# A change to a kernel

A Trainium2 kernel in Tile. Each change is traced through the code before it is run; then its result is given, and at the end why.

## The inputs

From the reference program:

~~~python
D_MODEL = 1024
BATCH = 1
SEQ = 1024
DEPTH = 1
N_Q_HEADS = 8
N_KV_HEADS = 2
HEAD_DIM = 64
WINDOW = 128
ATTN_BLOCK = WINDOW
ROPE_THETA = 10000.0
MLSTM_HEADS = 4
MLSTM_HEAD_DIM = 128
MLSTM_CHUNK = 64
CONV_WIDTH = 4
D_FF = -(-8 * D_MODEL // (3 * 256)) * 256
NORM_EPS = 1e-6
ATTN_Q_WIDTH = N_Q_HEADS * HEAD_DIM
ATTN_KV_WIDTH = N_KV_HEADS * HEAD_DIM
MLSTM_WIDTH = MLSTM_HEADS * MLSTM_HEAD_DIM
IN_SPLIT_SIZES = (ATTN_Q_WIDTH, ATTN_KV_WIDTH, ATTN_KV_WIDTH,
                  MLSTM_WIDTH, MLSTM_WIDTH, MLSTM_WIDTH, MLSTM_WIDTH,
                  MLSTM_HEADS, MLSTM_HEADS, D_MODEL, D_MODEL)
IN_WIDTH = sum(IN_SPLIT_SIZES)
RET_HEADS = 8
DSA_HEADS = 8
RET_WIDTH = RET_HEADS * HEAD_DIM
DSA_WIDTH = DSA_HEADS * HEAD_DIM
MIX_WIDTH = RET_WIDTH + DSA_WIDTH
IDX_HEADS = 8
IDX_DIM = 64
TOPK_MAX = 256
RET_CHUNK = 128
Q_BLOCK = 128
D_FF_2 = 2816
CONV_WIDTH_2 = 3
EPS = 1e-6
_drawn_inputs = setup_inputs
def setup_inputs(seed=0):
    out = dict(first_inputs(seed))
    for name, value in second_inputs(seed + 1).items():
        if name != "x":
            out[name + "_2"] = value
    return out
def setup_inputs(seed=0):
    import zlib
    import numpy as np
    out = dict(_drawn_inputs(seed))
    spreads = {}
    factors = {'conv_b': 8.0,
     'attn_sinks': 7.722,
     'mix_norm_post_2': 4.027,
     'ffn_norm_pre_2': 3.753,
     'ffn_norm_post_2': 5.511,
     'conv_b_2': 7.57}
    for name, (base, spread) in spreads.items():
        noise = np.random.default_rng([zlib.crc32(name.encode()), seed]).standard_normal(out[name].shape)
        drawn = base * np.exp(spread * noise) if base else spread * noise
        out[name] = __import__('jax').numpy.asarray(drawn.astype(out[name].dtype))
    for name, factor in factors.items():
        out[name] = (out[name] * factor).astype(out[name].dtype)
    return out
~~~

## The kernel

This version passes the check below. Parts that the changes do not touch are left out, as marked.

~~~python
import itertools
import math
from contextlib import ExitStack
import numpy as np
import concourse.bass as bass
from concourse import mybir
F32 = mybir.dt.float32
F32R = mybir.dt.float32r
BF16 = mybir.dt.bfloat16
I32 = mybir.dt.int32
AF = mybir.ActivationFunctionType
ALU = mybir.AluOpType
AX = mybir.AxisListType
P = 128
S = 1024
D = 1024
NT = S // P
KT = D // P
NF = 22
EPS = 1e-6
HALF = 512
# ... lines 22 to 26 left out
C_NORMW = C_CONVB + 8
C_GPREM = C_NORMW + 4
NCOLS = C_GPREM + 8
# ... lines 30 to 42 left out
def pipeline(n, stages):
    for step in range(n + len(stages) - 1):
        for k in reversed(range(len(stages))):
            if stages[k] and 0 <= step - k < n:
                stages[k](step - k)
class Steps:
    def __init__(self):
        self.now, self.due, self.quota = 0, {}, 0.0
    def at(self, lag, fn, early=False):
        self.due.setdefault((self.now + lag, early), []).append(fn)
    def run(self, early=False):
        for fn in self.due.pop((self.now, early), []):
            fn()
class Builder:
    def __init__(self, tc, I, out, dbg=None):
        self.tc, self.nc, self.I, self.out, self.dbg = tc, tc.nc, I, out, dbg or {}
    def pool(self, es, name, bufs=1, space=None):
        kw = dict(name=name, bufs=bufs, reuse_waits="tile")
        if space is not None:
            kw["space"] = space
        return es.enter_context(self.tc.tile_pool(**kw))
    def setup(self, es):
        nc = self.nc
        self.split_engine = nc.vector
        self.big = self.pool(es, "big", 3)
        self.wp = self.pool(es, "wp")
        self.cp = self.pool(es, "cp")
        self.rows = self.pool(es, "rows", 3)
        self.psp = es.enter_context(self.tc.tile_pool(name="psp", bufs=8, space=bass.MemoryType.PSUM))
        self.dram = es.enter_context(self.tc.tile_pool(name="dram", bufs=1, space=bass.MemoryType.DRAM))
        self.ident = self.cp.tile([P, P], F32, name="ident")
        nc.sync.dma_start(self.ident, self.I["ident"])
        self.cols = self.cp.tile([P, NCOLS], F32, name="cols")
        nc.sync.dma_start(self.cols, self.I["cols"])
        self.shift_f = self.cp.tile([P, KT], F32, name="shift_f")
        self.ones = self.cp.tile([P, P], F32, name="ones")
        nc.vector.memset(self.ones, 1.0)
        self.ccol = self.cp.tile([P, KT], F32, name="ccol")
# ... lines 81 to 86 stand in the diff
        return self.psp.tile([P, 512], F32, tag="pd", bufs=4, name="pd")
    def bigtile(self, shape, dt):
        return self.big.tile(shape, dt, tag="big", name="big")
    def weights(self, src, n=2048, dst=None):
        nc = self.nc
        raw = self.wp.tile([P, n], F32, tag="raw", bufs=1, name="raw")
        nc.sync.dma_start(raw, src)
        hi = dst([P, n]) if dst else self.wp.tile([P, n], F32R, tag="whi", bufs=2, name="whi")
        nc.scalar.activation(hi, raw, AF.Copy)
        lo = dst([P, n]) if dst else self.wp.tile([P, n], F32R, tag="wlo", bufs=2, name="wlo")
        self.split_engine.tensor_tensor(out=lo, in0=raw, in1=hi.bitcast(F32), op=ALU.subtract)
        return hi, lo
    def mm3(self, ps, lh, ll, rh, rl, start, stop):
        mm = self.nc.tensor.matmul
        mm(ps, lh, rh, start=start, stop=False)
        mm(ps, lh, rl, start=False, stop=False)
        mm(ps, ll, rh, start=False, stop=stop)
    def row(self, src):
        t = self.rows.tile([P, D], F32, tag="row", name="row")
        self.nc.sync.dma_start(t, src.partition_broadcast(P))
        return t
    def rstd(self, pool, ssum, n, width, eps=EPS):
        nc = self.nc
        v = pool.tile([P, width], F32, tag="rs_v", bufs=8, name="rs_v")
        nc.vector.tensor_scalar(v, ssum, 1.0 / n, eps, op0=ALU.mult, op1=ALU.add)
        r = pool.tile([P, width], F32, tag="rs_r", bufs=8, name="rs_r")
        nc.gpsimd.tensor_tensor(out=r, in0=v, in1=self.mhalf[:, :width], op=ALU.pow)
        return r
    def norm_rows(self, pool, x, xn, arow):
        nc = self.nc
        junk = pool.tile([P, D], BF16, tag="junk", bufs=1, name="junk")
        ss = pool.tile([P, 1], F32, tag="ss", bufs=8, name="ss")
        nc.scalar.activation(junk, x, AF.Square, accum_out=ss)
        r = self.rstd(pool, ss, D, 1)
        nc.vector.scalar_tensor_tensor(xn, x, r, arow, op0=ALU.mult, op1=ALU.mult)
    def transpose_split(self, x, c0, tbl, big, kt0, nkt, shift=None):
        nc = self.nc
        for g in range(0, nkt, 4):
# ... lines 125 to 128 left out
            src = ps[:, : n * P].rearrange("p (k t) -> p k t", k=n)
            hi = big[:, 0, kt0 + g : kt0 + g + n, tbl * P : (tbl + 1) * P]
# ... lines 131 to 139 left out
    def out_proj(self, pool, bigs, unit0, x_src, x_dst, grow, arow, shift, w0):
# ... lines 141 to 144 left out
        def part(u, w, tb):
# ... lines 146 to 148 left out
            junk = pool.tile([P, D], BF16, tag="junk", bufs=1, name="junk")
            nc.scalar.activation(junk[:, :256], ps[:, :256], AF.Square, accum_out=sss[:, tb, u : u + 1])
        def finish(tb):
            xin = pool.tile([P, D], F32, tag="xin", bufs=2, name="xin")
            nc.sync.dma_start(xin, x_src[tb * P : (tb + 1) * P, :])
            ss = pool.tile([P, 1], F32, tag="ss1", bufs=8, name="ss1")
# ... lines 155 to 159 left out
        def turn(tb):
            if tb % 4 == 0:
                nxt.append(self.bigtile([P, 2, KT, HALF], F32R))
            self.transpose_split(mix[:, tb, :], 0, tb % 4, nxt[-1], 0, KT, shift)
# ... lines 164 to 173 left out
    def ffn(self, pool, bigs, unit_gu, unit_dn, conv, x_src, x_dst, grow, arow):
        nc = self.nc
        acc = None
        nxt = []
        if True:
# ... lines 179 to 182 left out
                wh, wl = self.weights(self.I["wu"][unit_gu + f], dst=hid_tile if f == 0 else None)
# ... lines 184 to 221 left out
            def down(gs):
                nonlocal acc
                ws = [self.weights(self.I["wu"][unit_dn + g]) for g in gs]
                if acc is None:
                    acc = self.bigtile([P, NT, D], F32)
                for tb in range(NT):
                    tok = slice(tb * P, (tb + 1) * P)
# ... lines 229 to 245 left out
            def finish(tb):
                a = acc[:, tb, :]
                if arow is None:
                    if tb == 0:
                        nxt.append(self.bigtile([P, NT, D], F32))
                    xin = nxt[0][:, tb, :]
                else:
                    xin = pool.tile([P, D], F32, tag="xin", bufs=2, name="xin")
                nc.sync.dma_start(xin, x_src[tb * P : (tb + 1) * P, :])
                ss = pool.tile([P, 1], F32, tag="ss1", bufs=8, name="ss1")
                junk = pool.tile([P, D], BF16, tag="junk", bufs=1, name="junk")
# ... lines 257 to 259 left out
                nc.vector.scalar_tensor_tensor(xin, a, r, xin, op0=ALU.mult, op1=ALU.add)
                nc.sync.dma_start(x_dst[tb * P : (tb + 1) * P, :], xin)
                if arow is not None:
                    self.norm_rows(pool, xin, a, arow)
            def turn(tb):
                if tb % 4 == 0:
                    nxt.append(self.bigtile([P, 2, KT, HALF], F32R))
                self.transpose_split(acc[:, tb, :], 0, tb % 4, nxt[-1], 0, KT)
# ... lines 268 to 274 left out
                    gate_up(ready)
                    ready += 1
                if ready < NF and len(groups) == NF // 2 or ready < NF - 3:
                    gate_up(ready)
                    ready += 1
                down(gs)
            if arow is not None:
# ... lines 282 to 296 stand in the diff
        g = (R_GPOSTM, None, R_GPREF, R_GPOSTF)[j]
        c0 = D * (2 + j)
        acc = tile()
        nc.gpsimd.memset(acc, 0.0)
        nc.sync.dma_start(acc[0:1, :], self.I["b_ada"][:, c0 : c0 + D])
        raws = []
        for k in range(KT + 1):
            if k < KT:
                raws.append(tile())
                nc.sync.dma_start(raws[k], self.I["w_ada"][k * P : (k + 1) * P, c0 : c0 + D])
            if k:
                nc.vector.scalar_tensor_tensor(acc, raws[k - 1], self.ccol[:, k - 1 : k], acc, op0=ALU.mult, op1=ALU.add)
                yield
        if g is None:
            ps = self.pd()
            for k in range(KT):
                nc.tensor.matmul(ps[:, k : k + 1], acc[:, k * P : (k + 1) * P], self.ones[:, 0:1], start=True, stop=True)
            nc.scalar.activation(self.shift_f, ps[:, :KT], AF.Copy)
            return
        gv = tile()
        nc.sync.dma_start(gv[0:1, :], self.I["rowvecs"][g : g + 1, :])
        for c in range(2):
            cs = slice(c * 512, (c + 1) * 512)
            ps = self.pd()
            nc.tensor.matmul(ps, self.ones, acc[:, cs], start=True, stop=True)
# ... lines 322 to 372 stand in the diff
        for k in range(KT):
            w = slice(k * n, (k + 1) * n)
            self.mm3(ps[:, :n], big[:, 0, k, tok], big[:, 1, k, tok], wh[:, w], wl[:, w], k == 0, k == KT - 1)
        return ps
    def feat_major(self, bigs, h, wh, wl, j, n=256):
        ps = self.pd()
        for k in range(KT):
# ... lines 380 to 396 stand in the diff
            steps.at(lag, lambda i=i: piece(i), early=True)
        return w
    def t1k(self, name):
        return self.mx.tile([P, 256], F32, tag="t1k", bufs=self.rings[0], name=name)
    def t2k(self, name, dt=F32):
        return self.mx.tile([P, 512], dt, tag="t2k", bufs=self.rings[1], name=name)
    def rotate(self, src, heads, tb):
# ... lines 404 to 407 left out
        sv, av, bv = (x.rearrange("p (h d) -> p h d", d=64) for x in (src, a, b))
        nc.vector.tensor_tensor(out=av, in0=sv, in1=cos[:, None, :].to_broadcast([P, heads, 64]), op=ALU.mult)
        for o, i in ((0, 32), (32, 0)):
            nc.vector.tensor_tensor(
                out=bv[:, :, o : o + 32], in0=sv[:, :, i : i + 32],
                in1=sin[:, None, o : o + 32].to_broadcast([P, heads, 32]), op=ALU.mult)
        nc.gpsimd.tensor_tensor(out=a, in0=a, in1=b, op=ALU.add)
        return a
    def split_keys(self, k, st):
        nc = self.nc
        v = st.rearrange("p (h v e d) -> p h v e d", h=2, v=2, e=2)
        for h in range(2):
            sb = k[:, None, h * 64 : (h + 1) * 64].to_broadcast([P, 2, 64])
            nc.scalar.activation(v[:, h, 0], sb, AF.Copy)
            nc.gpsimd.tensor_tensor(out=v[:, h, 1], in0=sb, in1=v[:, h, 0].bitcast(F32), op=ALU.subtract)
    def stack_keys(self, st, dsts, tb):
        nc = self.nc
        ps = self.ps()
        for i in range(4):
            nc.tensor.transpose(ps[:, i * P : (i + 1) * P], st[:, i * P : (i + 1) * P].bitcast(F32), self.ident)
        for h, dst in enumerate(dsts):
            nc.scalar.activation(
                dst[:, :, tb * P : (tb + 1) * P], ps[:, h * 256 : (h + 1) * 256].rearrange("p (v t) -> p v t", t=P), AF.Copy)
    def split_heads(self, src):
        nc = self.nc
        st = self.t2k("qs", F32R)
        v = st.rearrange("p (h v d) -> p h v d", h=4, v=2)
        sv = src.rearrange("p (h d) -> p h d", d=64)
        nc.scalar.activation(v[:, :, 0, :], sv, AF.Copy)
        nc.gpsimd.tensor_tensor(out=v[:, :, 1, :], in0=sv, in1=v[:, :, 0, :].bitcast(F32), op=ALU.subtract)
        return st
    def stack_heads(self, st, dst):
        nc = self.nc
        ps = self.ps()
# ... lines 442 to 455 stand in the diff
            out=r, in0=pos[:, :, None].to_broadcast([P, NT, 32]), in1=inv[:, None, :].to_broadcast([P, NT, 32]), op=ALU.mult)
        for scale in (4096.0, 1.0):
            nc.vector.tensor_scalar(k, r, 1.0 / (2 * math.pi * scale), MAGIC, op0=ALU.mult, op1=ALU.add)
            nc.vector.tensor_scalar(k, k, MAGIC, None, op0=ALU.subtract)
            for piece in TWO_PI:
                nc.vector.scalar_tensor_tensor(r, k, -piece * scale, r, op0=ALU.mult, op1=ALU.add)
        cs = self.rows.tile([P, 2, NT, 64], F32, tag="row", name="cs1")
        cos, sin = cs[:, 0], cs[:, 1]
        lim = 3.1415925
        c = tmp.tile([P, NT, 32], F32, name="rc")
        nc.vector.tensor_scalar(c, r, math.pi / 2, None, op0=ALU.add)
        nc.vector.tensor_scalar(k, c, math.pi, -2 * math.pi, op0=ALU.is_gt, op1=ALU.mult)
        nc.vector.tensor_add(c, c, k)
        for t in (r, c):
            nc.vector.tensor_scalar(t, t, lim, -lim, op0=ALU.min, op1=ALU.max)
        nc.scalar.activation(sin[:, :, 32:64], r, AF.Sin)
        nc.scalar.activation(cos[:, :, 0:32], c, AF.Sin)
        nc.vector.tensor_copy(cos[:, :, 32:64], cos[:, :, 0:32])
        nc.vector.tensor_scalar(sin[:, :, 0:32], sin[:, :, 32:64], -1.0, None, op0=ALU.mult)
        self.cos, self.sin = cos, sin
    def swa_keys(self, steps, kt, va, gates):
        nc = self.nc
        def project(tb, ps):
            k = self.rotate(ps[:, :128], 2, tb)
            nc.scalar.activation(va[:, tb, :], ps[:, 128:256], AF.Copy)
            nc.vector.tensor_tensor(out=gates[:, tb, :], in0=ps[:, 256:264], in1=self.bif, op=ALU.add)
            st = self.t2k("ks", F32R)
            steps.at(1, lambda: self.split_keys(k, st), early=True)
            steps.at(2, lambda: self.stack_keys(st, [kt[:, h] for h in range(2)], tb), early=True)
        return project
    def swa_unit(self, steps, g, kt, va):
        nc = self.nc
        sink, nsink = self.sinks[:, g * 4 : (g + 1) * 4], self.nsinks[:, g * 4 : (g + 1) * 4]
        def project(tb, ps):
            q = self.rotate(ps[:, :256], 4, tb)
            nk = 2 if tb else 1
            n = nk * P
            it = {}
            def split():
                it["q"] = self.split_heads(q)
            def turn():
                it["qt"] = self.t2k("qt", F32R)
                self.stack_heads(it["q"], it["qt"])
            def scores():
                keys = slice((tb + 1 - nk) * P, (tb + 1) * P)
# ... lines 501 to 503 left out
                for a in range(2):
                    s = self.t2k("sws")
                    it["s"].append(s)
# ... lines 507 to 517 left out
                es = self.mx.tile([P, 4], F32, tag="sw_es", bufs=3, name="sw_es")
# ... lines 519 to 540 left out
            def scale():
                den = it["den"]
                nc.vector.reciprocal(den, den)
                y = it["yn"] = self.t1k("y")
                nc.vector.tensor_tensor(
                    out=y.rearrange("p (h d) -> p h d", d=64), in0=it["y"][:, :256].rearrange("p (h d) -> p h d", d=64),
                    in1=den[:, :, None].to_broadcast([P, 4, 64]), op=ALU.mult)
# ... lines 548 to 576 left out
        nc.scalar.activation(e, e, AF.Exp, scale=-1.0)
# ... lines 578 to 583 left out
        nc.scalar.activation(e, e, AF.Ln, bias=1.0)
# ... lines 585 to 627 left out
        ps = self.ps()
# ... lines 629 to 634 left out
        big = self.bigtile([P, 8 * S], F32)
# ... lines 636 to 655 left out
        st = {"qk": qk, "tho": tho}
# ... lines 657 to 664 left out
    def mlstm_pair(self, steps, pool, p, st):
# ... lines 666 to 738 left out
        def finish(h, c):
# ... lines 740 to 748 left out
            def turn():
                for j in range(2):
                    nc.tensor.transpose(pys[j][:, c * P : (c + 1) * P], y[:, j * P : (j + 1) * P], self.ident)
                if c == 3:
                    for j in range(2):
                        yt = self.t2k("lnt")
                        hd = 2 * p + j
                        nc.vector.tensor_scalar(yt, pys[j], self.cols[:, C_NORMW + hd : C_NORMW + hd + 1], 0.5, op0=ALU.mult, op1=ALU.mult)
                        nc.sync.dma_start(self.ym[:, hd, h * HALF : (h + 1) * HALF], yt)
# ... lines 758 to 769 left out
        self.nc.scalar.activation(tg, ps, AF.Tanh, scale=0.5)
        self.nc.sync.dma_start(dst[:, 2 * u + j, h * HALF : (h + 1) * HALF], tg)
    def merge_load(self, dst, src, k):
        nc = self.nc
        raw = self.rows.tile([P, S], F32, tag="row", name="yraw")
# ... lines 775 to 777 left out
    def merge_unit(self, steps, out, u):
        nc = self.nc
        ts = {}
        def fetch(j, h):
            f, tok = 2 * u + j, slice(h * HALF, (h + 1) * HALF)
            ts[j, h] = []
            for b in range(2):
                tg = self.mx.tile([P, HALF], F32, tag=f"mtg{b}", bufs=3 - b, name="mtg")
                nc.sync.dma_start(tg, (self.tga, self.tgm)[b][:, f, tok])
                ts[j, h].append(tg)
        def part(j, h, b, ps):
# ... lines 789 to 792 left out
            if b == 0:
                if (j, h) != (1, 1):
                    steps.at(1, lambda: fetch(j + (h == 1), 1 - h), early=True)
                return
            f = 2 * u + j
            def add():
                nc.gpsimd.tensor_tensor(out=sm, in0=sm, in1=tg, op=ALU.add)
            def split():
                hi = out[h][:, 0, f, :]
                nc.scalar.activation(hi, sm, AF.Copy, scale=0.5)
                nc.vector.scalar_tensor_tensor(out[h][:, 1, f, :], sm, 0.5, hi.bitcast(F32), op0=ALU.mult, op1=ALU.subtract)
# ... lines 804 to 810 stand in the diff
        self.ym = self.dram.tile([P, 4, S], F32, name="ym_d")
        self.tga = self.dram.tile([P, KT, S], F32, name="tga_d")
        self.tgm = self.dram.tile([P, KT, S], F32, name="tgm_d")
# ... lines 814 to 820 stand in the diff
        bg = []
        def tick(body, pace=1.0):
            steps.run(early=True)
            steps.quota += pace
            while steps.quota >= 1:
                steps.quota -= 1
                if bg and next(bg[0], bg) is bg:
                    bg.pop(0)
            body()
            steps.run()
            steps.now += 1
# ... lines 832 to 848 stand in the diff
                    part = self.merge_unit(steps, out, u)
                    for j in range(2):
                        for h in range(2):
                            for b in range(2):
                                def body():
                                    ps = self.pd()
                                    tok = slice(h * HALF, (h + 1) * HALF)
                                    for k in range(4):
                                        c = slice(b * 1024 + k * 256 + j * P, b * 1024 + k * 256 + (j + 1) * P)
# ... lines 858 to 868 stand in the diff
                    else:
                        if u == 3:
                            p = int(name[4])
                            st, conv, values, ogate = self.mlstm_units(lambda: self.mls, p)
                        fn = values if u == 2 else ogate
                    for tb in range(NT):
                        tick(lambda: fn(tb, self.tok_major(bigs, tb, *w, n)), pace)
                else:
                    if name[:4] == "pair":
                        fn, pace = (lambda j, h, ps: conv(u, j, h, ps)), 0.38
                    else:
                        if u == 0:
                            self.mlstm_pair(steps, self.mls, p, st)
                        if (name, u) == ("gm", 3):
                            assert not bg
                            es2.close()
                            self.mx, self.rings = self.pool(es2, "mg"), (0, 2)
                            ys = [self.bigtile([P, 2, 4, S], F32R), self.mx.tile([P, 2, 4, S], F32R, name="ysplit")]
                            for k in range(4):
                                steps.at(k, lambda k=k: self.merge_load(ys[0], self.ya, k))
                                steps.at(4 + k, lambda k=k: self.merge_load(ys[1], self.ym, k))
                            out = [self.bigtile([P, 2, KT, HALF], F32R) for _ in range(2)]
                        fn, pace = (lambda j, h, ps: self.branch_gate((self.tga, self.tgm)[p], u, j, h, ps)), 0.38
                    for j in range(2):
                        for h in range(2):
                            ps = self.pd()
                            for half in range(2):
                                def body():
                                    for k in range(4 * half, 4 * half + 4):
                                        c = slice(k * 256 + j * P, k * 256 + (j + 1) * P)
                                        self.mm3(ps, w[0][:, c], w[1][:, c], bigs[h][:, 0, k, :], bigs[h][:, 1, k, :], k == 0, k == KT - 1)
                                    if half:
                                        fn(j, h, ps)
                                tick(body, pace)
                if (name, u) == ("pair0", 3):
                    es2.close()
                    self.mx, self.rings = self.pool(es2, "mls"), (3, 10)
                    self.mls = self.mx
                    bg += [self.ada_rest(j) for j in range(4)]
                w = w2
            while bg:
                if next(bg[0], bg) is bg:
                    bg.pop(0)
            while steps.due:
# ... lines 913 to 938 stand in the diff
        nc.sync.dma_start(cs, I["cossin2"])
        self.cos, self.sin = cs[:, 0], cs[:, 1]
        self.causal = pool.tile([P, P], F32, name="causal")
        nc.sync.dma_start(self.causal, I["causal"])
        self.upper = pool.tile([P, P], F32, name="upper")
        nc.sync.dma_start(self.upper, I["upper"])
        self.rtab = pool.tile([P, 16], F32, name="rtab")
        nc.sync.dma_start(self.rtab, I["rtab"])
    @staticmethod
    def chunks(n):
        return [(0, n)] if n <= 512 else [(0, n // 2), (n // 2, n // 2)]
    def index_unit(self, steps, kit):
        nc = self.nc
        def project(tb, ps):
            nc.scalar.activation(self.wabs[:, tb, :], ps[:, 128:136], AF.Abs, scale=(8 * 64) ** -0.5)
            nc.scalar.activation(self.wsgn[:, tb, :], ps[:, 128:136], AF.Sign)
            nc.scalar.activation(self.av[:, tb, :], ps[:, 136:200], AF.Copy)
            k = self.rotate(ps[:, :128], 2, tb)
            st = self.t2k("ks", F32R)
            steps.at(1, lambda: self.split_keys(k, st))
            steps.at(2, lambda: self.stack_keys(st, (kit, self.kat), tb))
        return project
    def index_scores(self, steps, u, kit, qring, isc):
        nc = self.nc
        def project(tb, ps):
            q = self.rotate(ps[:, :256], 4, tb)
            qt = next(qring)
            n = (tb + 1) * P
            box = []
            def scores(h):
                hd = 4 * u + h
                rl = self.rows.tile([P, S], F32, tag="row", name="rl")
                for c0, cn in self.chunks(n):
                    ps = self.pd()
                    for v in range(2):
                        nc.tensor.matmul(ps[:, :cn], qt[:, h * P : (h + 1) * P], kit[:, v, c0 : c0 + cn], start=v == 0, stop=v == 1)
                    nc.scalar.activation(rl[:, c0 : c0 + cn], ps[:, :cn], AF.Relu, scale=self.wabs[:, tb, hd : hd + 1])
# ... lines 976 to 983 left out
            steps.at(1, lambda: box.append(self.split_heads(q)), early=True)
            steps.at(2, lambda: self.stack_heads(box[0], qt), early=True)
# ... lines 986 to 988 left out
    def top_k(self, isc):
# ... lines 990 to 999 left out
        for i, tb in enumerate(tbs):
# ... lines 1001 to 1003 left out
        def count(f, i, op, out):
            w = (tbs[i] + 1) * P
            junk = self.mx.tile([P, S], BF16, tag="tk_junk", bufs=1, name="tk_junk")
            nc.vector.tensor_scalar(junk[:, :w], isc[tbs[i]], f[:, i : i + 1], 0.0, op0=op, op1=ALU.add, accum_out=out[:, i : i + 1])
        def signs(f, i):
            w = (tbs[i] + 1) * P
            junk = self.mx.tile([P, S], BF16, tag="tk_junka", bufs=1, name="tk_junka")
# ... lines 1011 to 1038 left out
        lo, hi, up = (tile(k, I32) for k in ("lo", "hi", "up"))
        lo, hi, ua = lo[:, a0:], hi[:, a0:], up[:, a0:]
        nc.vector.tensor_scalar(lo, ta, 0xFFFF, None, op0=ALU.bitwise_and)
        nc.vector.tensor_scalar(lo, lo, 1.0, None, op0=ALU.add)
        nc.vector.tensor_scalar(hi, ta, 16, 0xFFFF, op0=ALU.logical_shift_right, op1=ALU.bitwise_and)
# ... lines 1044 to 1046 left out
        nc.vector.scalar_tensor_tensor(ua, hi, 16, lo, op0=ALU.logical_shift_left, op1=ALU.bitwise_or)
# ... lines 1048 to 1060 left out
        for i, tb in reversed(list(enumerate(tbs))):
# ... lines 1062 to 1080 left out
        big = self.bigtile([P, 8 * S], F32)
# ... lines 1082 to 1088 left out
        def turn(v, dst, tb):
            ps = self.ps()
            for j in range(2):
                nc.tensor.transpose(ps[:, j * P : (j + 1) * P], v[:, j * P : (j + 1) * P], self.ident)
            nc.scalar.activation(dst[:, :, tb * P : (tb + 1) * P], ps[:, :256].rearrange("p (j t) -> p j t", j=2), AF.Copy)
# ... lines 1094 to 1180 left out
        for i, tb in enumerate((NT - 1 - k, k)):
# ... lines 1182 to 1187 left out
        pos, dens = {}, {}
        def start():
            for tb in tbs:
                pos[tb] = self.psp.tile([P, 512], F32, tag="py", bufs=1, name="py") if tb == tbs[0] else self.pd()
# ... lines 1192 to 1214 left out
        def turn(s, pts):
            for c, c0 in enumerate(range(0, NT + 1, 4)):
                m = min(4, NT + 1 - c0)
                ps = self.ps()
                for b in range(m):
                    nc.tensor.transpose(ps[:, b * P : (b + 1) * P], s[:, (c0 + b) * P : (c0 + b + 1) * P], self.ident)
                pt = self.t2k("dpt")
                if c == 1:
                    nc.vector.tensor_copy(pt[:, : m * P], ps[:, : m * P])
                else:
                    nc.scalar.activation(pt[:, : m * P], ps[:, : m * P], AF.Copy)
                pts.append(pt)
# ... lines 1227 to 1244 left out
    def block2_mixer(self, bigs):
        nc = self.nc
        ET = mybir.EngineType
        self.ret = self.dram.tile([P, 4, S], F32, name="ret_d")
        self.aq = self.dram.tile([S, 512], F32, name="aq_d")
        wu = lambda name, g=0: self.I["wu"][UNITS[name] + g]
        with ExitStack() as es:
# ... lines 1252 to 1263 left out
            self.kat = pool.tile([P, 2, S], F32R, name="kat")
# ... lines 1265 to 1279 left out
            for i, (name, g) in enumerate(units):
                tbs = range(2 if name == "iq" else 0, NT)
                m = len(tbs)
                if name == "kx":
                    fn = self.index_unit(steps, kit)
                elif name == "iq":
                    fn = self.index_scores(steps, g, kit, qring, isc)
                elif name == "aq":
                    fn = self.sparse_queries(g)
                else:
                    if name == "rq":
                        ret = self.retention_units(steps, g)
                    fn = ret[name]
                nxt = units[i + 1] if i + 1 < len(units) else ("wout2", 0)
                w2 = self.weights_later(steps, wu(*nxt), range(m - 4, m))
# ... lines 1295 to 1316 left out
            def ret_part(i, eng):
                h, kt = divmod(i, 4)
                raw = self.rows.tile([P, HALF], F32, tag="row", name="rraw")
                nc.sync.dma_start(raw, self.ret[:, kt, h * HALF : (h + 1) * HALF])
                hi = out[h][:, 0, kt, :]
                nc.scalar.activation(hi, raw, AF.Copy)
                eng.tensor_tensor(out=out[h][:, 1, kt, :], in0=raw, in1=hi.bitcast(F32), op=ALU.subtract)
            for k in range(NT // 2):
                head = self.sparse_pair(steps, k, qts, sring, isc, out)
                for h in range(8):
                    if h == 1 and k < NT // 2 - 1:
                        nxt = load(k + 1, 0)
                    if (k, h) == (0, 2):
                        w2 = self.weights_later(steps, wu("wout2", 1), range(4, 8))
                    steps.run(early=True)
                    head(h)
                    steps.run()
                    if k and h in (3, 5):
                        ret_part(2 * k - 2 + h // 5, nc.gpsimd)
                    steps.now += 1
# ... lines 1337 to 1339 left out
            while steps.due:
                steps.run(early=True)
                steps.run()
                steps.now += 1
        return out, (w, w2)
    def run(self):
        I = self.I
        vec = lambda i: self.row(I["rowvecs"][i : i + 1, :])
        mod = lambda i: self.row(self.modrow[i : i + 1, :])
        with ExitStack() as es:
            self.setup(es)
# ... lines 1351 to 1358 stand in the diff
                bigs = self.ffn(pool, bigs, UNITS["gu"], UNITS["dn"], False, x1, x2, mod(3), vec(R_MPRE2))
            bigs, w0 = self.block2_mixer(bigs)
            with ExitStack() as es2:
                pool = self.pool(es2, "of2")
                bigs = self.out_proj(pool, bigs, UNITS["wout2"], x2, x3, vec(R_MPOST2), vec(R_FPRE2), None, w0)
                self.ffn(pool, bigs, UNITS["gu2"], UNITS["dn2"], True, x3, self.out, vec(R_FPOST2), None)
INV_FREQ = (np.float64(10000.0) ** (-np.arange(32) / 32.0)).astype(np.float32)
def _unit(w, cols):
    w = w[:, cols]
    return np.ascontiguousarray(w.reshape(-1, P, w.shape[1]).transpose(1, 0, 2)).reshape(P, -1)
def _pairs(w, n, width=256):
    return [_unit(w, slice(i * width, (i + 1) * width)) for i in range(n)]
def _gate_up(g, u):
    return [_unit(np.concatenate([g[:, i * P : (i + 1) * P], u[:, i * P : (i + 1) * P]], 1), slice(None)) for i in range(NF)]
def _down(w):
    return [_unit(w[i * 256 : (i + 1) * 256], slice(None)) for i in range(NF // 2)]
def _unit_table():
    t, n = {}, 0
    for name, count in (("qa", 2), ("pair0", 4), ("pair1", 4), ("ga", 4), ("gm", 4), ("br", 4), ("wout", 4), ("gu", NF),
# ... lines 1378 to 1382 left out
UNITS = _unit_table()
def host_arrays(inp):
# ... lines 1385 to 1401 left out
    w2 = a["w_in_2"][0]
# ... lines 1403 to 1430 left out
    sel = np.zeros((36, 4, P), f)
    for h in range(4):
        sel[h, h] = sel[32 + h, h] = 1
# ... lines 1434 to 1443 left out
    pos = np.arange(P)[:, None]
# ... lines 1445 to 1465 left out
~~~

## The check

Each version is built for the chip and then run in the instruction-level simulator with its race detector on. The run must end, and the outputs must be finite and agree with the reference within bounds. A version can fail by a data race, a semaphore race, a deadlock, NaN or inf, wrong values, a read of memory that it has not written, or a refusal by the build. The simulator fills memory that was never written with NaN and refuses most reads of bytes that still belong to an earlier tile. Tile gives a tile its slot at its first write; tiles of one tag take their slots in the order in which the code first writes them, while other ready work may be reordered; a deadlock over slots is found when the kernel is built.

## Change 1, to the kernel above

~~~diff
--- before.py
+++ after.py
@@ -81,6 +81,8 @@
         nc.sync.dma_start(self.ccol, self.I["c"])
         self.mhalf = self.cp.tile([P, 8], F32, name="mhalf")
         nc.vector.memset(self.mhalf, -0.5)
+        self.zeros = self.cp.tile([P, 8], F32, name="zeros")
+        nc.vector.memset(self.zeros, 0.0)
     def ps(self):
         return self.psp.tile([P, 512], F32, tag="pa", bufs=3, name="pa")
     def pd(self):
@@ -282,15 +284,6 @@
                 turn(NT - 2)
                 turn(NT - 1)
         return nxt
-    def ada_part(self, acc, stage, c0):
-        nc = self.nc
-        n = acc.shape[1]
-        nc.gpsimd.memset(acc, 0.0)
-        nc.sync.dma_start(acc[0:1, :], self.I["b_ada"][:, c0 : c0 + n])
-        for k in range(KT):
-            raw = stage(k)
-            nc.sync.dma_start(raw, self.I["w_ada"][k * P : (k + 1) * P, c0 : c0 + n])
-            nc.vector.scalar_tensor_tensor(acc, raw, self.ccol[:, k : k + 1], acc, op0=ALU.mult, op1=ALU.add)
     def ada_rest(self, j):
         nc = self.nc
         tile = lambda: self.rows.tile([P, D], F32, tag="row", name="row")
@@ -322,51 +315,65 @@
             nc.vector.scalar_tensor_tensor(acc[0:1, cs], ps[0:1, :], 1.0 if j == 2 else 0.0, gv[0:1, cs], op0=ALU.add, op1=ALU.mult)
             yield
         nc.sync.dma_start(self.modrow[j : j + 1, :], acc[0:1, :])
-    def first_norm(self):
-        nc = self.nc
-        bigs = []
+    def first_norm(self, pool, gp):
+        nc, I = self.nc, self.I
         xt = self.bigtile([P, KT, S], F32)
         stg = [self.bigtile([P, 4, 2048], F32) for _ in range(2)]
-        with ExitStack() as es:
-            pool = self.pool(es, "n1")
-            acc = pool.tile([P, 2048], F32, name="ada_acc")
-            ss = pool.tile([P, NT], F32, name="n1_ss")
-            xs = []
-            for tb in range(NT):
-                xin = pool.tile([P, D], F32, tag="xin", bufs=4, name="xin")
-                nc.sync.dma_start(xin, self.I["x"][tb * P : (tb + 1) * P, :])
-                xs.append(xin)
-            self.ada_part(acc, lambda k: stg[k // 4][:, k % 4, :], 0)
-            def stat(tb):
-                junk = pool.tile([P, D], BF16, tag="junk", bufs=1, name="junk")
-                nc.scalar.activation(junk, xs[tb], AF.Square, accum_out=ss[:, tb : tb + 1])
-                r = self.rstd(pool, ss[:, tb : tb + 1], D, 1)
-                nc.scalar.activation(xs[tb], xs[tb], AF.Copy, scale=r)
-            def turn(tb):
-                for g in range(2):
-                    ps = self.ps()
-                    for k in range(4):
-                        kt = g * 4 + k
-                        nc.tensor.transpose(ps[:, k * P : (k + 1) * P], xs[tb][:, kt * P : (kt + 1) * P], self.ident)
-                    nc.scalar.activation(xt[:, g * 4 : g * 4 + 4, tb * P : (tb + 1) * P], ps.rearrange("p (k t) -> p k t", k=4), AF.Copy)
-            pipeline(NT, [stat, turn])
-            ps = self.pd()
-            for j in range(2 * KT):
-                nc.tensor.matmul(ps[:, j : j + 1], acc[:, j * P : (j + 1) * P], self.ones[:, 0:1], start=True, stop=True)
-            ab = pool.tile([P, 2, KT], F32, name="n1_ab")
-            nc.scalar.activation(ab[:, 1, :], ps[:, 0:KT], AF.Copy)
-            nc.vector.scalar_tensor_tensor(ab[:, 0, :], ps[:, KT : 2 * KT], 1.0, self.cols[:, C_GPREM : C_GPREM + KT], op0=ALU.add, op1=ALU.mult)
-            for h in range(2):
-                big = self.bigtile([P, 2, KT, HALF], F32R)
-                bigs.append(big)
-                for k in range(KT):
-                    src = xt[:, k, h * HALF : (h + 1) * HALF]
-                    nc.vector.tensor_scalar(src, src, ab[:, 0, k : k + 1], ab[:, 1, k : k + 1], op0=ALU.mult, op1=ALU.add)
-                    hi = big[:, 0, k, :]
-                    nc.scalar.activation(hi, src, AF.Copy)
-                    eng = nc.gpsimd if k % 3 == 2 else nc.vector
-                    eng.tensor_tensor(out=big[:, 1, k, :], in0=src, in1=hi.bitcast(F32), op=ALU.subtract)
-        return bigs
+        acc = pool.tile([P, 2048], F32, name="ada_acc")
+        ss = pool.tile([P, NT], F32, name="n1_ss")
+        eps = pool.tile([P, 1], F32, name="n1_eps")
+        nc.gpsimd.memset(eps, EPS)
+        nc.gpsimd.memset(acc, 0.0)
+        xs = []
+        ada = lambda k: nc.sync.dma_start(stg[k // 4][:, k % 4, :], I["w_ada"][k * P : (k + 1) * P, 0:2048])
+        for tb in range(NT):
+            xin = pool.tile([P, D], F32, tag="xin", bufs=6, name="xin")
+            nc.sync.dma_start(xin, I["x"][tb * P : (tb + 1) * P, :])
+            xs.append(xin)
+            if tb == 5:
+                self.load_rope(gp)
+                nc.sync.dma_start(acc[0:1, :], I["b_ada"][:, 0:2048])
+            if tb >= 5:
+                ada(tb - 5)
+        for k in range(3, KT):
+            ada(k)
+        def stat(tb):
+            junk = pool.tile([P, D], BF16, tag="junk", bufs=1, name="junk")
+            m = ss[:, tb : tb + 1]
+            nc.scalar.activation(junk, xs[tb], AF.Square, scale=D ** -0.5, accum_out=m)
+            nc.gpsimd.tensor_tensor(out=m, in0=m, in1=eps, op=ALU.add)
+            nc.gpsimd.tensor_tensor(out=m, in0=m, in1=self.mhalf[:, 0:1], op=ALU.pow)
+        def scale(tb):
+            nc.scalar.activation(xs[tb], xs[tb], AF.Copy, scale=ss[:, tb : tb + 1])
+        def turn(tb):
+            for g in range(2):
+                ps = self.ps()
+                for k in range(4):
+                    kt = g * 4 + k
+                    nc.tensor.transpose(ps[:, k * P : (k + 1) * P], xs[tb][:, kt * P : (kt + 1) * P], self.ident)
+                nc.scalar.activation(xt[:, g * 4 : g * 4 + 4, tb * P : (tb + 1) * P], ps.rearrange("p (k t) -> p k t", k=4), AF.Copy)
+        pipeline(NT, [stat, scale, turn])
+        self.rope_tables(pool)
+        for k in range(KT):
+            nc.vector.scalar_tensor_tensor(acc, stg[k // 4][:, k % 4, :], self.ccol[:, k : k + 1], acc, op0=ALU.mult, op1=ALU.add)
+        ps = self.pd()
+        for j in range(2 * KT):
+            nc.tensor.matmul(ps[:, j : j + 1], acc[:, j * P : (j + 1) * P], self.ones[:, 0:1], start=True, stop=True)
+        ab = gp.tile([P, 2, KT], F32, name="n1_ab")
+        nc.vector.tensor_copy(ab[:, 1, :], ps[:, 0:KT])
+        nc.vector.scalar_tensor_tensor(ab[:, 0, :], ps[:, KT : 2 * KT], 1.0, self.cols[:, C_GPREM : C_GPREM + KT], op0=ALU.add, op1=ALU.mult)
+        return xt, ab
+    def modulate(self, xt, ab, big, h, k):
+        nc = self.nc
+        src = xt[:, k, h * HALF : (h + 1) * HALF]
+        a, b = ab[:, 0, k : k + 1], ab[:, 1, k : k + 1]
+        if k % 2:
+            nc.vector.tensor_scalar(src, src, a, b, op0=ALU.mult, op1=ALU.add)
+        else:
+            nc.scalar.activation(src, src, AF.Identity, scale=a, bias=b)
+        hi = big[:, 0, k, :]
+        nc.scalar.activation(hi, src, AF.Copy)
+        nc.vector.tensor_tensor(out=big[:, 1, k, :], in0=src, in1=hi.bitcast(F32), op=ALU.subtract)
     def tok_major(self, bigs, tb, wh, wl, n):
         big, tok = bigs[tb // 4], slice(tb % 4 * P, (tb % 4 + 1) * P)
         ps = self.pd()
@@ -380,17 +387,17 @@
             w = slice(k * n + j * P, k * n + (j + 1) * P)
             self.mm3(ps, wh[:, w], wl[:, w], bigs[h][:, 0, k, :], bigs[h][:, 1, k, :], k == 0, k == KT - 1)
         return ps
-    def weights_later(self, steps, src, lags):
-        nc = self.nc
-        raw = self.wp.tile([P, 2048], F32, tag="raw", bufs=1, name="raw")
+    def weights_later(self, steps, src, lags, n=2048):
+        nc = self.nc
+        raw = self.wp.tile([P, n], F32, tag="raw", bufs=1, name="raw")
         nc.sync.dma_start(raw, src)
         w = []
-        n = 2048 // len(lags)
+        m = n // len(lags)
         def piece(i):
             if i == 0:
-                w.append(self.wp.tile([P, 2048], F32R, tag="whi", bufs=2, name="whi"))
-                w.append(self.wp.tile([P, 2048], F32R, tag="wlo", bufs=2, name="wlo"))
-            c = slice(i * n, (i + 1) * n)
+                w.append(self.wp.tile([P, n], F32R, tag="whi", bufs=2, name="whi"))
+                w.append(self.wp.tile([P, n], F32R, tag="wlo", bufs=2, name="wlo"))
+            c = slice(i * m, (i + 1) * m)
             nc.scalar.activation(w[0][:, c], raw[:, c], AF.Copy)
             nc.gpsimd.tensor_tensor(out=w[1][:, c], in0=raw[:, c], in1=w[0][:, c].bitcast(F32), op=ALU.subtract)
         for i, lag in enumerate(lags):
@@ -442,14 +449,16 @@
         for h in range(4):
             nc.tensor.transpose(ps[:, h * P : (h + 1) * P], st[:, h * P : (h + 1) * P].bitcast(F32), self.ident)
         nc.scalar.activation(dst, ps, AF.Copy)
+    def load_rope(self, pool):
+        self.posi = pool.tile([P, NT], I32, name="posi")
+        self.nc.sync.dma_start(self.posi, self.I["pos"])
+        self.inv = pool.tile([P, 32], F32, name="inv")
+        self.nc.sync.dma_start(self.inv, self.I["inv_freq"].partition_broadcast(P))
     def rope_tables(self, tmp):
         nc = self.nc
-        posi = tmp.tile([P, NT], I32, name="posi")
-        nc.sync.dma_start(posi, self.I["pos"])
         pos = tmp.tile([P, NT], F32, name="posf")
-        nc.vector.tensor_copy(pos, posi)
-        inv = tmp.tile([P, 32], F32, name="inv")
-        nc.sync.dma_start(inv, self.I["inv_freq"].partition_broadcast(P))
+        nc.vector.tensor_copy(pos, self.posi)
+        inv = self.inv
         r = tmp.tile([P, NT, 32], F32, name="rang")
         k = tmp.tile([P, NT, 32], F32, name="rk")
         nc.vector.tensor_tensor(
@@ -804,7 +813,7 @@
             add()
             steps.at(1, split)
         return part
-    def block1_mixer(self, bigs):
+    def block1_mixer(self):
         nc = self.nc
         ET = mybir.EngineType
         self.ya = self.dram.tile([P, 4, S], F32, name="ya_d")
@@ -814,7 +823,7 @@
         self.modrow = self.dram.tile([4, D], F32, name="modrow")
         wu = lambda name, i=0: self.I["wu"][UNITS[name] + i]
         steps = Steps()
-        seq = [("k0", 0), ("qa", 0), ("qa", 1)]
+        seq = [("qa", 0), ("qa", 1)]
         for p, gate in enumerate(("ga", "gm")):
             seq += [(f"pair{p}", w) for w in (3, 0, 1, 2)] + [(gate, u) for u in range(4)]
         seq += [("br", u) for u in range(4)]
@@ -832,17 +841,44 @@
         with ExitStack() as es:
             gp = self.pool(es, "gp")
             gates = gp.tile([P, NT, 8], F32, name="gates")
+            es.enter_context(self.tc.manual_schedule(engines={ET.PE, ET.DVE, ET.Activation, ET.Pool}))
             with ExitStack() as es2:
-                tmp = self.pool(es2, "swt")
-                self.load_block1_consts(gp, tmp)
-                self.rope_tables(tmp)
+                tmp = self.pool(es2, "n1")
+                xt, ab = self.first_norm(tmp, gp)
+                w = self.weights_later(steps, self.I["wu0"], range(4), KT * 264)
             es2 = ExitStack()
             self.mx, self.rings = self.pool(es2, "mx1"), (6, 10)
             swa = self.pool(es2, "swa")
             kt = swa.tile([P, 2, 2, S], F32R, name="swa_k")
             va = swa.tile([P, NT, P], F32, name="swa_v")
-            w = self.weights(self.I["wu0"], KT * 264)
-            es.enter_context(self.tc.manual_schedule(engines={ET.PE, ET.DVE, ET.Activation, ET.Pool}))
+            self.load_block1_consts(gp)
+            bigs = [self.bigtile([P, 2, KT, HALF], F32R) for _ in range(2)]
+            steps.run(early=True)
+            for i in range(4):
+                self.modulate(xt, ab, bigs[0], 0, i)
+            fn = self.swa_keys(steps, kt, va, gates)
+            for i in range(2 * KT):
+                h, k = divmod(i, KT)
+                if i % 2 == 0 and i < 6:
+                    steps.now += 1
+                    steps.run(early=True)
+                if i == 6:
+                    steps.now += 1
+                    w2 = self.weights_later(steps, wu("qa", 0), (3, 3, 3, 4))
+                if i + 4 < 2 * KT:
+                    self.modulate(xt, ab, bigs[(i + 4) // KT], *divmod(i + 4, KT))
+                if k == 0:
+                    pss = [self.pd() if h == 0 else self.psp.tile([P, 512], F32, tag="py", bufs=1, name="py") if q == 3 else self.ps() for q in range(4)]
+                for q in range(4):
+                    c, tok = slice(k * 264, (k + 1) * 264), slice(q * P, (q + 1) * P)
+                    self.mm3(pss[q][:, :264], bigs[h][:, 0, k, tok], bigs[h][:, 1, k, tok], w[0][:, c], w[1][:, c], k == 0, k == KT - 1)
+                if k == KT - 1:
+                    for q in range(4):
+                        fn(4 * h + q, pss[q])
+                if i in (10, 13, 15):
+                    steps.now += 1
+                    steps.run(early=True)
+            w = w2
             for i, (name, u) in enumerate(seq):
                 w2 = self.weights_later(steps, wu(*(seq[i + 1] if i + 1 < len(seq) else ("wout", 0))), range(4, 8))
                 if name == "br":
@@ -858,11 +894,9 @@
                                         self.mm3(ps, w[0][:, c], w[1][:, c], ys[b][:, 0, k, tok], ys[b][:, 1, k, tok], k == 0, k == 3)
                                     part(j, h, b, ps)
                                 tick(body, 0)
-                elif name in ("k0", "qa") or name[:4] == "pair" and u >= 2:
+                elif name == "qa" or name[:4] == "pair" and u >= 2:
                     n, pace = 256, 0.6
-                    if name == "k0":
-                        n, fn, pace = 264, self.swa_keys(steps, kt, va, gates), 0
-                    elif name == "qa":
+                    if name == "qa":
                         fn, pace = self.swa_unit(steps, u, kt, va), 1.4
                         if u == 0:
                             bg.append(self.mlstm_gates(gates, gp))
@@ -913,26 +947,26 @@
                 tick(lambda: None, 0)
             es2.close()
         return out, (w,)
-    def load_block1_consts(self, pool, tmp):
+    def load_block1_consts(self, pool):
         nc, I = self.nc, self.I
         self.bif = pool.tile([P, 8], F32, name="bif")
         nc.sync.dma_start(self.bif, I["b_if"].partition_broadcast(P))
         self.sinks = pool.tile([P, 8], F32, name="sinks")
         nc.sync.dma_start(self.sinks, I["sinks"].partition_broadcast(P))
-        self.nsinks = pool.tile([P, 8], F32, name="nsinks")
-        nc.vector.tensor_scalar(self.nsinks, self.sinks, -1.0, None, op0=ALU.mult)
         self.band = pool.tile([P, 256], F32, name="band")
         nc.sync.dma_start(self.band, I["band"])
-        sel = tmp.tile([36, 512], F32, name="sel")
-        nc.sync.dma_start(sel, I["sel"])
+        self.nsinks = pool.tile([P, 8], F32, name="nsinks")
+        nc.gpsimd.tensor_sub(self.nsinks, self.zeros, self.sinks)
+        self.identb = pool.tile([P, P], BF16, name="identb")
+        nc.gpsimd.tensor_copy(self.identb, self.ident)
         self.selr = pool.tile([36, 512], F32R, name="selr")
-        nc.vector.tensor_copy(self.selr, sel)
-        self.identb = pool.tile([P, P], BF16, name="identb")
-        nc.vector.tensor_copy(self.identb, self.ident)
-        lm = tmp.tile([P, P], F32, name="lmask_f")
-        nc.sync.dma_start(lm, I["lmask"])
         self.lmask = pool.tile([P, 512], BF16, name="lmask")
-        nc.vector.tensor_copy(self.lmask.rearrange("p (c l) -> p c l", c=4), lm[:, None, :].to_broadcast([P, 4, P]))
+        sel = self.t2k("sel")
+        nc.sync.dma_start(sel[0:36, :], I["sel"])
+        nc.gpsimd.tensor_copy(self.selr, sel[0:36, :])
+        lm = self.t2k("lmask_f")
+        nc.sync.dma_start(lm[:, :P], I["lmask"])
+        nc.gpsimd.tensor_copy(self.lmask.rearrange("p (c l) -> p c l", c=4), lm[:, None, :P].to_broadcast([P, 4, P]))
     def load_block2_consts(self, pool):
         nc, I = self.nc, self.I
         cs = self.rows.tile([P, 2, NT, 64], F32, tag="row", name="cs2")
@@ -1351,8 +1385,7 @@
             x1 = self.dram.tile([S, D], F32, name="x1_d")
             x2 = self.dram.tile([S, D], F32, name="x2_d")
             x3 = self.dram.tile([S, D], F32, name="x3_d")
-            bigs = self.first_norm()
-            bigs, w0 = self.block1_mixer(bigs)
+            bigs, w0 = self.block1_mixer()
             with ExitStack() as es2:
                 pool = self.pool(es2, "of1")
                 bigs = self.out_proj(pool, bigs, UNITS["wout"], I["x"], x1, mod(0), mod(2), self.shift_f, w0)
~~~

### Trace

1. Hunks in order.
 - setup: new `self.zeros` [P,8], memset on DVE.
 - `ada_part` is removed.
 - `first_norm(pool, gp)`: keeps `xt` and two `stg` tiles (tag big, 3 slots), xin bufs 6, eps column, rope load, per-block stat/scale/turn, then returns `xt, ab`. `modulate` is new.
 - `weights_later`: width parameter `n`, piece width `m`.
 - `load_rope`/`rope_tables`: the DMAs are split from the arithmetic.
 - `block1_mixer`: "k0" leaves `seq`. `manual_schedule` over PE, DVE, Activation and Pool now opens before `first_norm`. A hand-written key loop of 16 trips uses PSUM tags pd (4), pa (3), py (1), with hand-placed `steps.now` increments.
 - `load_block1_consts`: casts move to Pool, staging to tag t2k.
 - `run`: calls `block1_mixer()` alone.

2. `zeros` is written in setup before `tensor_sub(self.nsinks, self.zeros, self.sinks)`. All operands are SBUF, which Pool may use. `eps` and `mhalf` are also written before use. `ss` columns are written by `accum_out=m` before the eps add. All settled by those lines.

3. Does the xin ring stall the loads? Eight tiles share six slots, so the load for tb=6 waits for `turn(0)`. Its transposes need xin 0, `ident` and pa, none of them behind that load on the sync queue. `ada(0)` is issued at tb=5, ahead of it. `stat(0)` needs xin 0, `eps` and `mhalf`. No circle here.

4. Big slots: `xt`, `stg[0]` and `stg[1]` take three of 32 KiB. `bigs[0]` and `bigs[1]` are first written in `modulate`, after the eight accumulations into `acc` have read both `stg` tiles. Those reads precede on DVE and do not need `bigs`. The last use of `xt` is `modulate` for trip i=11. This fits.

5. Space before the mixer: big 96 KiB, weights 5 × 8448 B (about 41 KiB), rows 12 KiB, n1 about 8 + 24 + 2 + 3 KiB, gp and cp about 12 KiB; about 198 KiB, against about 208 KiB usable. The weight width 2112 was already used through `self.weights(self.I["wu0"], KT * 264)`.

6. `modulate` operands: ACT Identity with [P,1] scale and bias, DVE `tensor_scalar` with two F32 [P,1] scalars of one dtype. Both are legal, and `hi` is written before the subtraction reads it. `ab[:, 1, :]` is copied from PSUM by DVE, which has PSUM access.

7. Step counter through the key loop. `weights_later(..., range(4), ...)` at now=0 makes pieces due at 0, 1, 2, 3. The run before the loop does piece 0; i=0, 2, 4 raise now to 1, 2, 3 and do pieces 1, 2, 3. With m = 2112/4 = 528 = two k blocks, trip i=0 (k=0) reads columns 0..263 and trip 6 reads 1584..1847 in piece 3. All are written before their reads.

8. i=6: now=4, and the next weights get lags (3,3,3,4), due at 7, 7, 7, 8. i=7: h=0 finishes, `fn(0..3)` runs at now=4, so the four `split_keys` are due at 5 and the four `stack_keys` at 6.

9. PSUM for the halves. At i=0, h=0: four `self.pd()`. At i=8, h=1: the expression gives `self.ps()` for q=0, 1, 2 and py for q=3. So all three pa slots are taken at i=8 by accumulators whose last matmul is at i=15 and whose readers are `fn(4 + q, pss[q])`, also at i=15. The transposes of `turn` have long released pa by then.

10. Does anything ask for pa between i=8 and i=15? i=10: now=5, only splits run, which use SBUF. i=13: now=6, the four `stack_keys` run; each does `ps = self.ps()` and then `nc.tensor.transpose(ps[...])`. The first is a fourth pa tile while three are live. Its first write must wait for the release of `pss[0]`, which waits for the reads in `fn(4, pss[0])`, which wait for the matmuls of trips 14 and 15 into `pss[0]`.

11. Could PE run trips 14 and 15 first? The code order puts the transposes after trip 13's matmuls and before trip 14's. ET.PE is in `manual_schedule(engines={...})`, opened before this loop, so PE keeps the written order rather than the scheduler's. The Trainium skill's TensorE page allows only weight loads to be pulled ahead; matmuls, and a transpose is one, start and complete in program order. So the transpose waits for matmuls queued behind it: a cycle. The free pd banks do not help, since `stack_keys` names tag pa. The old "k0" unit held pd tiles through `tok_major`, so pa was free for it.

12. Remaining places. i=15: `fn(4..7)` at now=6 queues work at 7 and 8; then now=7 runs three weight pieces and the splits. The first `tick` for ("qa", 0) runs early at now=7 and then calls `tok_major` over all eight k blocks, columns 0..2047. Piece 3 (columns 1536..2047) is due at 8, in the next tick. So k=6 and 7 at tb=0 read `whi`/`wlo` columns not yet written in that tile. This is a second fault, a read of unwritten data, but only a running kernel meets it: pieces 0 to 2 have already given the tiles their slots.

13. `load_block1_consts` stages `sel` and `lm` in t2k (ring 10), each written by DMA over the part that Pool reads. `rotate`'s slot lines are left out, so its t1k use is not judged.

14. Ranking: the pa cycle of steps 9 to 11 rests on slot counts and PE order, and slot deadlocks are found at build. The unwritten weight columns of step 12 would show only in simulation, later. The forecast is that the build finds the slot deadlock first; if PE were free to reorder, the unwritten read would be the first failure instead.

Verdict before the run: it deadlocks (chance of passing: 3 in 100).

### Result

The version deadlocked.

~~~text
DeadlockException: Deadlock detected!
Tile raw_764 (needed by I-765, InstDMACopy from kernel.py::393) is waiting for a slot of tag 'raw' (without tag= or offset=, a tile's tag is its name) of pool 'wp' (bufs=1); all of that tag's slots are held by raw_480.
Tile pa_652 (needed by I-653, InstMatmult from kernel.py::434) is waiting for a slot of tag 'pa' (without tag= or offset=, a tile's tag is its name) of pool 'psp' (bufs=3); all of that tag's slots are held by pa_551, pa_552, pa_553.
If the tiles on a line above must be live at the same time, raise bufs= for their tag or give some of them another tag.
  line 1495, in kernel: with tile.TileContext(nc) as tc:
~~~

## Trying a fix

Steps 9 to 11 found it: `pa_652` is the first `stack_keys` tile at i=13, and `pa_551` to `pa_553` are the h=1 accumulators. `raw_764`, likely ("qa", 1), waits behind `raw_480`, whose pieces come after that block. Step 12's lag of 4 is mended too.

~~~diff
--- before.py
+++ after.py
@@ -865,9 +865,9 @@
                 if i == 6:
                     steps.now += 1
-                    w2 = self.weights_later(steps, wu("qa", 0), (3, 3, 3, 4))
+                    w2 = self.weights_later(steps, wu("qa", 0), (3, 3, 3, 3))
                 if i + 4 < 2 * KT:
                     self.modulate(xt, ab, bigs[(i + 4) // KT], *divmod(i + 4, KT))
                 if k == 0:
-                    pss = [self.pd() if h == 0 else self.psp.tile([P, 512], F32, tag="py", bufs=1, name="py") if q == 3 else self.ps() for q in range(4)]
+                    pss = [self.pd() if h == 1 else self.psp.tile([P, 512], F32, tag="py", bufs=1, name="py") if q == 3 else self.ps() for q in range(4)]
                 for q in range(4):
                     c, tok = slice(k * 264, (k + 1) * 264), slice(q * P, (q + 1) * P)
~~~

The first half now holds pa and py, which `fn(0..3)` frees at i=7, so the transposes at i=13 find pa free while the second half accumulates in pd. All four weight pieces come due at 7 and run at i=15, before the first `tok_major`. No tile is added. The risk left is in the t1k and t2k rings around left-out lines of `rotate` and `swa_unit`, and in values never yet run. Chance of passing: 77 in 100.

The patched version passed the check.

The run confirms the two hunks together; the lag hunk was not tested alone, and the patched version was not run on a chip. The patch cures the slot fault. It gives up free `pd` slots for the first ("qa", 0) projection, which now waits until `fn(4..7)` has read a second-half accumulator. `stack_keys` was another place to try a mend, since `pd` was free at i=13 in the failing version. That `raw_764` belongs to ("qa", 1) remained an inference.

## Why change 1 failed

The deciding rule, from the check's text and the code: a tile takes its slot at its first write and waits until a slot of its tag is released, and the engines named to `manual_schedule` keep the written order. Before the change the key unit projected through `tok_major`, whose tile is `self.pd()`, which left `pa` to the stacks.

The second fault has its own rule: a weight piece must be written in the code before the matmul that reads its columns, since the check fails a read of memory that was not written.

On a chip. The build stops while the instructions are being ordered, so no program exists and nothing reaches a chip.

The trace in hindsight. Steps 9 to 11 decided it. The `pa` line of the message confirms the slot count. The last clause of step 14 is false: freeing PE alone would not break the cycle. Releasing any of the three `pa` tiles also needs the Activation copy into `va[:, tb, :]` in `fn(4..6)` at i=15. Activation keeps the written order too, and that copy stands behind the Activation copy of `stack_keys` at i=13, which reads `pa_652`. The trace did not name the `raw` wait, which is a consequence.

Step 12's second fault recounts from the code, but the failing build ended before any run could show it. The patched version does not have it, since `(3, 3, 3, 3)` puts all four pieces at 7. Step 13 left `rotate`'s slots unjudged because its lines are left out; the passing run shows that they suffice in the patched version.

To carry over. When a loop under a manual engine order keeps several PSUM accumulators open across trips, list every deferred callback that falls due between their first matmul and their last read and count the slots of the tag it takes; also check that each deferred weight piece is due before the trip that reads its columns.
